# A change to a kernel

A Trainium2 kernel in Tile for eight cores. Each change is traced through the code before it is run; then its result is given, and at the end why.

## The inputs

From the reference program:

~~~python
D_MODEL = 1024
BATCH = 1
SEQ = 2048
DEPTH = 1
D_INNER = 2 * D_MODEL
ATTN_HEADS = 16
ATTN_HEAD_DIM = 64
D_ATTN = ATTN_HEADS * ATTN_HEAD_DIM
DILATED_PATTERNS = ((128, 1), (512, 4), (2048, 16))
ATTN_BLOCK = 128
D_SSM = D_INNER - D_ATTN
SSM_HEAD_DIM = 64
SSM_HEADS = D_SSM // SSM_HEAD_DIM
SSM_GROUPS = 2
D_STATE = 128
CONV_K = 4
CHUNK = 128
D_CONV = D_SSM + 2 * SSM_GROUPS * D_STATE
D_IN_PROJ = 4 * D_ATTN + D_SSM + D_CONV + SSM_HEADS
NORM_EPS = 1e-6
DT_MIN = 1e-3
DT_MAX = 1e-1
kernel_name = 'hymba_dilated_attn_mamba2_hybrid'
_drawn_inputs = setup_float32
def setup_float32(seed: int = 0) -> dict:
    key = jax.random.key(0)
    ks = jax.random.split(key, 12)
    f32 = jnp.float32
    x = jax.random.normal(ks[0], (BATCH, SEQ, D_MODEL), f32)
    norm_pre_w = 1.0 + 0.1 * jax.random.normal(ks[1], (DEPTH, D_MODEL), f32)
    w_in = jax.random.normal(ks[2], (DEPTH, D_MODEL, D_IN_PROJ), f32) * D_MODEL ** -0.5
    conv_w = jax.random.normal(ks[3], (DEPTH, CONV_K, D_CONV), f32) * CONV_K ** -0.5
    conv_b = 0.02 * jax.random.normal(ks[4], (DEPTH, D_CONV), f32)
    dt0 = jnp.exp(jax.random.uniform(ks[5], (DEPTH, SSM_HEADS), f32, math.log(DT_MIN), math.log(DT_MAX)))
    dt_bias = dt0 + jnp.log(-jnp.expm1(-dt0))
    a_log = jnp.log(jax.random.uniform(ks[6], (DEPTH, SSM_HEADS), f32, 1.0, 16.0))
    d_skip = 1.0 + 0.1 * jax.random.normal(ks[7], (DEPTH, SSM_HEADS), f32)
    ssm_norm_w = 1.0 + 0.1 * jax.random.normal(ks[8], (DEPTH, D_SSM), f32)
    w_out = jax.random.normal(ks[9], (DEPTH, D_INNER, D_MODEL), f32) * D_INNER ** -0.5
    norm_post_w = 1.0 + 0.1 * jax.random.normal(ks[10], (DEPTH, D_MODEL), f32)
    return {'x': x, 'norm_pre_w': norm_pre_w, 'w_in': w_in, 'conv_w': conv_w, 'conv_b': conv_b,
            'dt_bias': dt_bias, 'a_log': a_log, 'd_skip': d_skip, 'ssm_norm_w': ssm_norm_w,
            'w_out': w_out, 'norm_post_w': norm_post_w}
def setup_float32(seed=0):
    import zlib
    import numpy as np
    out = dict(_drawn_inputs(seed))
    spreads = {}
    factors = {'conv_b': 2.979}
    for name, (base, spread) in spreads.items():
        noise = np.random.default_rng([zlib.crc32(name.encode()), seed]).standard_normal(out[name].shape)
        drawn = base * np.exp(spread * noise) if base else spread * noise
        out[name] = __import__('jax').numpy.asarray(drawn.astype(out[name].dtype))
    for name, factor in factors.items():
        out[name] = (out[name] * factor).astype(out[name].dtype)
    return out
def setup_inputs():
    return {k: jnp.asarray(v).astype(jnp.bfloat16) for k, v in setup_float32(0).items()}
~~~

## The kernel

This version passes the check below. Lines that stand in the diff are not repeated here, as marked.

~~~python
import concourse.bass as bass
import concourse.tile as tile
from concourse import mybir
from concourse.kernels.custom_comms.mesh import (
    tile_mesh_allgather_device,
    tile_mesh_alltoall_device,
)
BF = mybir.dt.bfloat16
F32 = mybir.dt.float32
ACT = mybir.ActivationFunctionType
ALU = mybir.AluOpType
GROUPS = [list(range(8))]
S, D = 2048, 1024
NT = S // 128
NCH = S // 512
def input_shard_spec():
    return {}
def kernel(tc, ins, outs):
    nc = tc.nc
    x = ins["x"]
    w_in = ins["w_in"]
    out = outs[0]
    pid = nc.partition_id()
    grp = pid // 4
    with (
        tc.sbuf_pool(name="const", bufs=1) as cp,
        tc.sbuf_pool(name="big", bufs=1) as bp,
        tc.sbuf_pool(name="work", bufs=2) as wp,
        tc.psum_pool(name="ps", bufs=1) as pp,
    ):
        nc.scalar.preload_act_table_set("exp_and_others")
        def mm_bank():
            return pp.tile([128, 512], F32, name="mm", bufs=4)
        def tp_bank():
            return pp.tile([128, 8, 128], BF, name="tp", bufs=2)
        ident = cp.tile([128, 128], BF, name="ident")
        nc.gpsimd.memset(ident[:], 0.0)
        nc.gpsimd.affine_select(
            out=ident[:], in_=ident[:], pattern=[[-1, 128]], compare_op=ALU.not_equal, fill=1.0,
            base=0, channel_multiplier=1,
        )
        mhalf = cp.tile([128, 4], F32, name="mhalf")
        nc.gpsimd.memset(mhalf[:], -0.5)
        eps = cp.tile([128, 1], F32, name="eps")
        nc.gpsimd.memset(eps[:], 1e-6)
        eps4 = cp.tile([128, 1], F32, name="eps4")
# ... lines 47 to 53 stand in the diff
        WALL = bp.tile([128, 8, 8, 128], BF, name="wall", tag="wall")
        W = {nm: WALL[:, i] for i, nm in enumerate(WG)}
        xin = []
        def load_x(t):
            xt = wp.tile([128, D], BF, name="xt", tag="e1", bufs=4)
            nc.sync.dma_start(out=xt[:], in_=x[0, 128 * t : 128 * (t + 1), :])
            xin.append(xt)
        def load_w(nm):
            nc.sync.dma_start(
# ... lines 63 to 74 stand in the diff
            for k in range(8):
                nc.vector.tensor_scalar(
                    out=WALL[:, i : i + n, k, :], in0=WALL[:, i : i + n, k, :], scalar1=npwf[:, k : k + 1],
                    scalar2=None, op0=ALU.mult,
                )
        def make_u(t):
            junk = wp.tile([128, D], BF, name="junk", tag="e2")
            rt = rs[:, t : t + 1]
            nc.scalar.activation(junk[:], xin[t][:], ACT.Square, accum_out=ss[:, t : t + 1])
            nc.vector.tensor_scalar(
                out=rt, in0=ss[:, t : t + 1], scalar1=1.0 / D, scalar2=1e-6, op0=ALU.mult, op1=ALU.add
            )
            nc.gpsimd.tensor_tensor(out=rt, in0=rt, in1=mhalf[:, 0:1], op=ALU.pow)
            xs = wp.tile([128, D], BF, name="xs", tag="e3")
            nc.vector.tensor_scalar(out=xs[:], in0=xin[t][:], scalar1=rt, scalar2=None, op0=ALU.mult)
# ... lines 90 to 126 stand in the diff
        nc.gpsimd.memset(ones_f[:], 1.0)
        tri_b = cp.tile([128, 128], BF, name="tri_b")
        nc.gpsimd.affine_select(
            out=tri_b[:], in_=ones_b[:], pattern=[[1, 128]], compare_op=ALU.is_ge, fill=0.0,
            base=0, channel_multiplier=-1,
# ... lines 132 to 137 stand in the diff
            out=mb[:, 0:128], in_=mb[:, 0:128], pattern=[[1, 128]], compare_op=ALU.is_ge, fill=-1e30,
            base=0, channel_multiplier=-1,
        )
        nc.gpsimd.affine_select(
            out=mb[:, 128:256], in_=mb[:, 128:256], pattern=[[-1, 128]], compare_op=ALU.is_ge, fill=-1e30,
            base=0, channel_multiplier=1,
        )
        QK = bp.tile([128, 4, S], BF, name="QK", tag="QK")
        QA, QB, KA, KB = (QK[:, i] for i in range(4))
        nc.gpsimd.memset(KA[64:128, :], 1.0)
# ... lines 148 to 169 stand in the diff
        KH = (KA, KB)
        HR = (slice(0, 64), slice(64, 128))
        def toks(T, rows, p, blk, n=1):
            if p == 0:
                lo = 128 * (blk - n + 1)
                return T[rows, lo : lo + 128 * n]
            if p == 1:
                r, m = blk % 4, blk // 4
                lo = r + 512 * (m - n + 1)
                return T[rows, lo : lo + 4 * (128 * n - 1) + 1 : 4]
            return T[rows, blk : blk + 16 * 127 + 1 : 16]
        def has_prev(p, blk):
            return (p == 0 and blk > 0) or (p == 1 and blk >= 4)
        MX = cp.tile([128, 2, 3, 16], F32, name="MX")
        def pass1(p, blk):
            n = 2 if has_prev(p, blk) else 1
            for h in range(2):
                ps = mm_bank()
                nc.tensor.matmul(
                    ps[:, 0 : 128 * n], lhsT=toks(QH[h], HR[h], p, blk), rhs=toks(KH[h], HR[h], p, blk, n),
                    start=True, stop=True,
                )
                jk = wp.tile([128, 256], BF, name="mjunk")
                nc.vector.tensor_tensor_reduce(
                    out=jk[:, 0 : 128 * n], in0=ps[:, 0 : 128 * n], in1=mb[:, 256 - 128 * n : 256],
                    scale=1.0, scalar=-3e38, op0=ALU.add, op1=ALU.max, accum_out=MX[:, h, p, blk : blk + 1],
                )
        cv = {}
        for nm in ("x", "B", "C"):
# ... lines 199 to 300 stand in the diff
            return cp.tile([128, NT, 2], F32, name=name)
        dtr = t32("dtr")
        nc.vector.tensor_tensor(out=dtr[:], in0=dps[:, 0:32].rearrange("p (t h) -> p t h", h=2), in1=b2(dtb), op=ALU.add)
        dta = t32("dta")
        nc.vector.tensor_scalar(out=dta[:], in0=dtr[:], scalar1=-1.0, scalar2=None, op0=ALU.mult)
        nc.vector.tensor_tensor(out=dta[:], in0=dta[:], in1=dtr[:], op=ALU.min)
        nc.scalar.activation(dta[:], dta[:], ACT.Exp)
        nc.scalar.activation(dta[:], dta[:], ACT.Ln, bias=1.0)
        dt = t32("dt")
        nc.vector.scalar_tensor_tensor(out=dt[:], in0=dtr[:], scalar=0.0, in1=dta[:], op0=ALU.max, op1=ALU.add)
        aneg = cp.tile([128, 2], F32, name="aneg")
        nc.scalar.activation(aneg[:], alog[:], ACT.Exp)
        nc.vector.tensor_scalar(out=aneg[:], in0=aneg[:], scalar1=-1.0, scalar2=None, op0=ALU.mult)
        adt = t32("adt")
        nc.vector.tensor_tensor(out=adt[:], in0=dt[:], in1=b2(aneg), op=ALU.mult)
        ahi = cp.tile([128, NT, 2], BF, name="ahi")
        nc.vector.tensor_copy(out=ahi[:], in_=adt[:])
        alo = cp.tile([128, NT, 2], BF, name="alo")
        nc.vector.tensor_tensor(out=alo[:], in0=adt[:], in1=ahi[:], op=ALU.subtract)
        csp = mm_bank()
        adt_f = adt[:].rearrange("p t h -> p (t h)")
        nc.tensor.matmul(csp[:, 0:32], lhsT=tri_f[:], rhs=adt_f, start=True, stop=True)
        nc.tensor.matmul(csp[:, 32:64], lhsT=ones_f[:], rhs=adt_f, start=True, stop=True)
        ncs = t32("ncs")
        nc.vector.tensor_scalar(
            out=ncs[:].rearrange("p t h -> p (t h)"), in0=csp[:, 0:32], scalar1=-1.0, scalar2=None, op0=ALU.mult
        )
        cdec = t32("cdec")
        nc.scalar.activation(cdec[:].rearrange("p t h -> p (t h)"), csp[:, 32:64], ACT.Exp)
        wst = t32("wst")
        nc.vector.tensor_tensor(
            out=wst[:].rearrange("p t h -> p (t h)"), in0=csp[:, 32:64], in1=ncs[:].rearrange("p t h -> p (t h)"), op=ALU.add
# ... lines 333 to 359 stand in the diff
            cbp = mm_bank()
            for j in range(4):
                t = slice(512 * c + 128 * j, 512 * c + 128 * (j + 1))
                nc.tensor.matmul(
                    cbp[:, 128 * j : 128 * (j + 1)], lhsT=cv["B"][:, t], rhs=cv["C"][:, t], start=True, stop=True
                )
            cb = wp.tile([128, 512], BF, name="cb", tag="cb")
            nc.vector.tensor_tensor(
                out=cb[:].rearrange("p (j l) -> p j l", j=4), in0=cbp[:].rearrange("p (j l) -> p j l", j=4),
                in1=tri_b[:].unsqueeze(1).to_broadcast([128, 4, 128]), op=ALU.mult,
            )
            wl, cse = [], []
            for h in range(2):
                sg = mm_bank()
                for j in range(4):
                    t = 4 * c + j
                    o = sg[:, 128 * j : 128 * (j + 1)]
                    nc.tensor.matmul(
                        o, lhsT=ahi[:, t, h : h + 1].to_broadcast([128, 128]), rhs=tri_b[:], start=True, stop=False
                    )
                    nc.tensor.matmul(
                        o, lhsT=alo[:, t, h : h + 1].to_broadcast([128, 128]), rhs=tri_b[:], start=False, stop=True
                    )
                L = wp.tile([128, 512], F32, name="L", tag="e4", bufs=3)
                for j in range(4):
                    t = 4 * c + j
                    nc.vector.tensor_scalar(
                        out=L[:, 128 * j : 128 * (j + 1)], in0=sg[:, 128 * j : 128 * (j + 1)],
                        scalar1=ncs[:, t, h : h + 1], scalar2=0.0, op0=ALU.add, op1=ALU.min,
                    )
# ... lines 390 to 398 stand in the diff
            stp = mm_bank()
            for j in range(4):
                t = 4 * c + j
                nc.tensor.matmul(
# ... lines 403 to 409 stand in the diff
                nc.vector.tensor_copy(out=prev[:], in_=hst[:])
                for h in range(2):
                    o = yp[:, 128 * j + 64 * h : 128 * j + 64 * (h + 1)]
                    nc.tensor.matmul(o, lhsT=wl[h][:, 128 * j : 128 * (j + 1)], rhs=XD[:, t, h, :], start=True, stop=False)
                    nc.tensor.matmul(
                        o, lhsT=cse[h][:, 128 * j : 128 * (j + 1)], rhs=prev[:, 64 * h : 64 * (h + 1)], start=False, stop=True
                    )
                for h in range(2):
                    hs = slice(64 * h, 64 * (h + 1))
                    nc.vector.scalar_tensor_tensor(
                        out=hst[:, hs], in0=hst[:, hs], scalar=cdec[:, t, h : h + 1],
                        in1=stp[:, 128 * j + 64 * h : 128 * j + 64 * (h + 1)], op0=ALU.mult, op1=ALU.add,
                    )
            y = wp.tile([128, 512], BF, name="y", tag="cacc")
            nc.vector.tensor_tensor(
                out=y[:], in0=yp[:], in1=XS[:, 4 * c : 4 * c + 4].rearrange("p t h d -> p (t h d)"), op=ALU.add
            )
            nc.vector.tensor_tensor(
                out=y[:], in0=y[:], in1=SZ[:, 4 * c : 4 * c + 4, :].rearrange("p t d -> p (t d)"), op=ALU.mult
            )
            tp = tp_bank()
# ... lines 431 to 436 stand in the diff
            for h in range(2):
                o = pp.tile([128, 512], F32, name="o", bufs=2)
                first = [True]
                def pv(kind_p, blk, pt, oap):
                    nc.tensor.matmul(
                        oap, lhsT=VV[h][:, kind_p, blk, :], rhs=pt, start=first[0], stop=False, skip_group_check=True
                    )
                    first[0] = False
                def stage(p, prev):
                    sp = mm_bank()
                    pt = wp.tile([128, 512], BF, name="pt", bufs=4)
                    if p < 2:
                        jobs = []
                        for j in range(4):
                            qb = 4 * c + j
                            kb = qb - (1 if p == 0 else 4) if prev else qb
                            if kb >= 0:
                                jobs.append((j, qb, kb))
                        if not jobs:
                            return
                        for j, qb, kb in jobs:
                            nc.tensor.matmul(
                                sp[:, 128 * j : 128 * (j + 1)], lhsT=toks(KH[h], KR[h], p, kb), rhs=toks(QH[h], KR[h], p, qb),
                                start=True, stop=True,
                            )
                        j0 = jobs[0][0]
                        nj = 4 - j0
# ... lines 464 to 474 stand in the diff
                    else:
                        for r in range(16):
                            lo = r + 512 * c
                            nc.tensor.matmul(
                                sp[:, 32 * r : 32 * (r + 1)], lhsT=toks(KH[h], KR[h], 2, r),
                                rhs=QH[h][KR[h], lo : lo + 16 * 31 + 1 : 16], start=True, stop=True,
# ... lines 481 to 490 stand in the diff
                stage(0, True)
                stage(1, False)
                stage(1, True)
# ... lines 494 to 501 stand in the diff
            for h in range(2):
                nc.vector.tensor_tensor(
# ... lines 504 to 515 stand in the diff
            nc.vector.tensor_scalar(
# ... lines 517 to 548 stand in the diff
            for hf in range(2):
                nc.scalar.activation(jo[:], op[hf][:], ACT.Square, accum_out=so[:, hf : hf + 1])
            nc.vector.tensor_tensor(out=so[:, 2:3], in0=so[:, 0:1], in1=so[:, 1:2], op=ALU.add)
            nc.scalar.activation(so[:, 3:4], so[:, 2:3], ACT.Ln, bias=eps[:], scale=1.0 / D)
            nc.scalar.activation(so[:, 3:4], so[:, 3:4], ACT.Exp, scale=-0.5)
            hid = wp.tile([128, D], BF, name="hid", tag="e1", bufs=4)
            nc.sync.dma_start(out=hid[:], in_=x[0, bass.ds(1024 * i + pid * 128, 128), :])
            res = wp.tile([128, D], BF, name="res", tag="e1", bufs=4)
            for hf in range(2):
                sl = slice(512 * hf, 512 * (hf + 1))
                tmp = wp.tile([128, 512], F32, name="otmp", tag="e3")
                nc.vector.scalar_tensor_tensor(
                    out=tmp[:], in0=op[hf][:], scalar=so[:, 3:4], in1=wpost[:, sl], op0=ALU.mult, op1=ALU.mult
                )
                nc.vector.tensor_tensor(out=res[:, sl], in0=tmp[:], in1=hid[:, sl], op=ALU.add)
            allo = ALLO[i][:]
            tile_mesh_allgather_device(tc, allo, res[:], "R p f -> S p R f", replica_groups=GROUPS)
            nc.sync.dma_start(
# ... lines 567 to 580 stand in the diff
~~~

## The check

Each version is built for the chip and then run in the instruction-level simulator with its race detector on. The run must end, and the outputs must be finite and agree with the reference within bounds. A version can fail by a data race, a semaphore race, a deadlock, NaN or inf, wrong values, a read of memory that it has not written, or a refusal by the build. The simulator fills memory that was never written with NaN and refuses most reads of bytes that still belong to an earlier tile. Tile gives a tile its slot at its first write; tiles of one tag take their slots in the order in which the code first writes them, while other ready work may be reordered; a deadlock over slots is found when the kernel is built.

## Change 1, to the kernel above

~~~diff
--- before.py
+++ after.py
@@ -47,7 +47,7 @@
         nc.gpsimd.memset(eps4[:], 4e-6)
         lnh = cp.tile([128, 1], F32, name="lnh")
         nc.gpsimd.memset(lnh[:], -0.6931471805599453)
-        WG = ["q", "k", "v", "x", "B", "C", "g", "z"]
+        WG = ["q", "k", "B", "C", "v", "x", "g", "z"]
         WOFF = {nm: 1024 * i + pid * 128 for i, nm in enumerate(["q", "k", "v", "g", "z", "x"])}
         WOFF["B"] = 6144 + grp * 128
         WOFF["C"] = 6400 + grp * 128
@@ -63,12 +63,13 @@
                 out=W[nm], in_=w_in[0, :, bass.ds(WOFF[nm], 128)].rearrange("(k p) c -> p k c", p=128)
             )
         npw = cp.tile([128, 8], BF, name="npw")
-        nc.scalar.dma_start(out=npw[:], in_=ins["norm_pre_w"][0, :].rearrange("(k p) -> p k", p=128))
+        for t in range(4):
+            load_x(t)
+        nc.sync.dma_start(out=npw[:], in_=ins["norm_pre_w"][0, :].rearrange("(k p) -> p k", p=128))
         npwf = cp.tile([128, 8], F32, name="npwf")
         nc.vector.tensor_copy(out=npwf[:], in_=npw[:])
-        for t in range(4):
-            load_x(t)
-        uT = bp.tile([128, 8, S], BF, name="uT", tag="uT")
+        uT = bp.tile([128, 8, 4 + S], BF, name="uT", tag="uT")
+        nc.vector.memset(uT[:, :, 0:4], 0.0)
         rs = cp.tile([128, NT], F32, name="rs")
         ss = cp.tile([128, NT], F32, name="ss")
         def fold_w(i, n):
@@ -90,37 +91,47 @@
             tp = tp_bank()
             for k in range(8):
                 nc.tensor.transpose(tp[:, k, :], xs[:, 128 * k : 128 * (k + 1)], ident[:])
-            nc.vector.tensor_copy(out=uT[:, :, 128 * t : 128 * (t + 1)], in_=tp[:])
-        for i in range(4):
-            load_w(WG[2 * i])
-            load_w(WG[2 * i + 1])
+            nc.vector.tensor_copy(out=uT[:, :, 4 + 128 * t : 4 + 128 * (t + 1)], in_=tp[:])
         wdt = cp.tile([128, 8, 2], BF, name="wdt")
+        load_w("q")
+        load_w("k")
+        make_u(0)
+        make_u(1)
+        fold_w(0, 2)
+        make_u(2)
+        make_u(3)
+        nc.sync.dma_start(
+            out=wdt[:], in_=w_in[0, :, bass.ds(6656 + pid * 2, 2)].rearrange("(k p) c -> p k c", p=128)
+        )
+        for t in range(4, 10):
+            load_x(t)
+        load_w("B")
+        load_w("C")
+        for t in range(10, NT):
+            load_x(t)
+        for nm in ("v", "x", "g", "z"):
+            load_w(nm)
         def bcast_row(name, ap, n):
             t = cp.tile([128, n], BF, name=name)
-            nc.scalar.dma_start(out=t[:], in_=ap.partition_broadcast(128))
+            nc.sync.dma_start(out=t[:], in_=ap.partition_broadcast(128))
             return t
         cw = {}
-        for nm, off in (("x", pid * 128), ("B", 1024 + grp * 128), ("C", 1280 + grp * 128)):
+        for nm, off in (("B", 1024 + grp * 128), ("C", 1280 + grp * 128), ("x", pid * 128)):
             t = cp.tile([128, 5], BF, name=f"cwb_{nm}")
-            nc.gpsimd.dma_start(
+            nc.sync.dma_start(
                 out=t[:, 0:4], in_=ins["conv_w"][0, :, bass.ds(off, 128)].rearrange("k c -> c k")
             )
-            nc.gpsimd.dma_start(
+            nc.sync.dma_start(
                 out=t[:, 4:5], in_=ins["conv_b"][0, bass.ds(off, 128)].rearrange("(c o) -> c o", o=1)
             )
             tf = cp.tile([128, 5], F32, name=f"cwf_{nm}")
             cw[nm] = (t, tf)
-        nc.gpsimd.dma_start(
-            out=wdt[:], in_=w_in[0, :, bass.ds(6656 + pid * 2, 2)].rearrange("(k p) c -> p k c", p=128)
-        )
         dtb = bcast_row("dtb", ins["dt_bias"][0, bass.ds(pid * 2, 2)], 2)
         alog = bcast_row("alog", ins["a_log"][0, bass.ds(pid * 2, 2)], 2)
         dsk = bcast_row("dsk", ins["d_skip"][0, bass.ds(pid * 2, 2)], 2)
         wpost = bcast_row("wpost", ins["norm_post_w"][0, :], D)
         snw = cp.tile([128, 8], BF, name="snw")
-        nc.scalar.dma_start(out=snw[:], in_=ins["ssm_norm_w"][0, :].rearrange("(k p) -> p k", p=128))
-        for t in range(4, NT):
-            load_x(t)
+        nc.sync.dma_start(out=snw[:], in_=ins["ssm_norm_w"][0, :].rearrange("(k p) -> p k", p=128))
         ones_b = cp.tile([128, 128], BF, name="ones_b")
         nc.gpsimd.memset(ones_b[:], 1.0)
         ones_f = cp.tile([128, 128], F32, name="ones_f")
@@ -132,6 +143,16 @@
         )
         tri_f = cp.tile([128, 128], F32, name="tri_f")
         nc.gpsimd.tensor_copy(out=tri_f[:], in_=tri_b[:])
+        big = cp.tile([128, 128], BF, name="big")
+        nc.gpsimd.memset(big[:], 3e38)
+        mko = cp.tile([128, 128], BF, name="mko")
+        nc.gpsimd.affine_select(
+            out=mko[:], in_=big[:], pattern=[[1, 128]], compare_op=ALU.is_ge, fill=0.0, base=0, channel_multiplier=-1,
+        )
+        mkp = cp.tile([128, 128], BF, name="mkp")
+        nc.gpsimd.affine_select(
+            out=mkp[:], in_=big[:], pattern=[[-1, 128]], compare_op=ALU.is_ge, fill=0.0, base=0, channel_multiplier=1,
+        )
         mb = cp.tile([128, 256], F32, name="mb")
         nc.gpsimd.memset(mb[:], 0.0)
         nc.gpsimd.affine_select(
@@ -148,22 +169,21 @@
         nc.gpsimd.memset(KB[0:64, :], 0.0)
         nc.gpsimd.memset(KB[0:1, :], 1.0)
         nc.gpsimd.memset(QB[0:64, :], 0.0)
-        VT = bp.tile([128, S], BF, name="VT", tag="VT")
+        VT = bp.tile([128, S], BF, name="VT")
         SG = bp.tile([128, S], BF, name="SG")
         SZ = bp.tile([128, NT, 128], BF, name="SZ")
-        raw = {}
-        for nm in ("x", "B", "C"):
-            raw[nm] = bp.tile([128, 4 + S], BF, name=f"raw_{nm}", tag=f"raw_{nm}")
-            nc.gpsimd.memset(raw[nm][:, 0:4], 0.0)
+        rawx = bp.tile([128, 4 + S], BF, name="raw_x", tag="raw_x")
+        nc.gpsimd.memset(rawx[:, 0:4], 0.0)
         def silu2(dst, src, scale):
             e = wp.tile([128, 512], BF, name="silu_e", tag="th", bufs=2)
-            nc.scalar.activation(e[:], src, ACT.Tanh, scale=scale)
+            ins = nc.scalar.activation(e[:], src, ACT.Tanh, scale=scale)
             nc.vector.scalar_tensor_tensor(out=dst, in0=e[:], scalar=1.0, in1=src, op0=ALU.add, op1=ALU.mult)
+            return ins
         def proj(nm, c):
             ps = mm_bank()
             for k in range(8):
                 nc.tensor.matmul(
-                    ps[:], lhsT=W[nm][:, k, :], rhs=uT[:, k, 512 * c : 512 * (c + 1)], start=k == 0, stop=k == 7
+                    ps[:], lhsT=W[nm][:, k, :], rhs=uT[:, k, 4 + 512 * c : 4 + 512 * (c + 1)], start=k == 0, stop=k == 7
                 )
             return ps
         QH = (QA, QB)
@@ -199,102 +219,70 @@
             cv[nm] = bp.tile([128, S], BF, name=f"cv_{nm}")
             t, f = cw[nm]
             nc.vector.tensor_scalar(out=f[:], in0=t[:], scalar1=0.5, scalar2=None, op0=ALU.mult)
-        def conv(nm, c):
+        def conv(nm, src, o, dst):
             f = cw[nm][1]
             acc = wp.tile([128, 512], BF, name="cacc", tag="cacc")
-            o = 4 + 512 * c
             nc.vector.tensor_scalar(
-                out=acc[:], in0=raw[nm][:, o - 3 : o - 3 + 512], scalar1=f[:, 0:1], scalar2=f[:, 4:5],
+                out=acc[:], in0=src[:, o - 3 : o - 3 + 512], scalar1=f[:, 0:1], scalar2=f[:, 4:5],
                 op0=ALU.mult, op1=ALU.add,
             )
             for k in range(1, 4):
                 nc.vector.scalar_tensor_tensor(
-                    out=acc[:], in0=raw[nm][:, o - 3 + k : o - 3 + k + 512], scalar=f[:, k : k + 1], in1=acc[:],
+                    out=acc[:], in0=src[:, o - 3 + k : o - 3 + k + 512], scalar=f[:, k : k + 1], in1=acc[:],
                     op0=ALU.mult, op1=ALU.add,
                 )
-            silu2(cv[nm][:, 512 * c : 512 * (c + 1)], acc[:], 1.0)
+            return silu2(dst, acc[:], 1.0)
         dps = pp.tile([128, 512], F32, name="o", bufs=2)
+        def ut_tile(k, t):
+            return uT[:, k, 4 + 128 * t : 4 + 128 * (t + 1)]
         for c in range(NCH):
             cs = slice(512 * c, 512 * (c + 1))
-            for t in range(4 * c, 4 * c + 4):
-                make_u(t)
-            if c == 0:
-                fold_w(0, 2)
             ps = proj("q", c)
             nc.scalar.mul(QA[0:64, cs], ps[0:64, :], 0.125)
             nc.scalar.mul(QB[64:128, cs], ps[64:128, :], 0.125)
             ps = proj("k", c)
             nc.scalar.copy(KA[0:64, cs], ps[0:64, :])
             nc.vector.tensor_copy(out=KB[64:128, cs], in_=ps[64:128, :])
-            for j in range(4):
-                pass1(0, 4 * c + j)
-                pass1(1, 4 * c + j)
             if c == 0:
-                fold_w(2, 6)
                 nc.vector.tensor_tensor(
                     out=wdt[:], in0=wdt[:], in1=npw[:].unsqueeze(2).to_broadcast([128, 8, 2]), op=ALU.mult
                 )
-            ps = proj("v", c)
-            nc.scalar.copy(VT[:, cs], ps[:])
-            for nm in ("x", "B", "C"):
-                ps = proj(nm, c)
-                nc.scalar.copy(raw[nm][:, 4 + 512 * c : 4 + 512 * (c + 1)], ps[:])
-                conv(nm, c)
-            ps = proj("g", c)
-            silu2(SG[:, cs], ps[:], 0.5)
-            ps = mm_bank()
-            for j in range(4):
-                t = 4 * c + j
-                for k in range(8):
-                    nc.tensor.matmul(
-                        ps[:, 128 * j : 128 * (j + 1)], lhsT=uT[:, k, 128 * t : 128 * (t + 1)], rhs=W["z"][:, k, :],
-                        start=k == 0, stop=k == 7,
-                    )
-            silu2(SZ[:, 4 * c : 4 * c + 4, :].rearrange("p a b -> p (a b)"), ps[:], 0.5)
             for t in range(4 * c, 4 * c + 4):
                 for k in range(8):
                     nc.tensor.matmul(
-                        dps[:, 2 * t : 2 * t + 2], lhsT=uT[:, k, 128 * t : 128 * (t + 1)], rhs=wdt[:, k, :],
-                        start=k == 0, stop=k == 7,
-                    )
-        for blk in range(16):
-            pass1(2, blk)
-        MXb = cp.tile([128, 96], BF, name="MXb")
-        nc.vector.tensor_copy(out=MXb[:], in_=MX[:].rearrange("q h p b -> q (h p b)"))
-        mtp = tp_bank()
-        nc.tensor.transpose(mtp[0:96, 0, :], MXb[:], ident[:])
-        MR = cp.tile([96, 128], BF, name="MR")
-        nc.vector.tensor_copy(out=MR[:], in_=mtp[0:96, 0, :])
-        ROWS = bp.tile([128, 3, S], BF, name="ROWS", tag="rows")
-        nc.gpsimd.memset(ROWS[0:65], 0.0)
-        for h, prt in ((0, 64), (1, 0)):
-            nc.sync.dma_start(
-                out=ROWS[prt : prt + 1, :, :].rearrange("o p (b q) -> o (p b) q", q=128),
-                in_=MR[48 * h : 48 * (h + 1), :],
-            )
-        mj = bp.tile([128, S], F32, name="mj", tag="mj")
-        nc.vector.tensor_tensor(
-            out=mj[0:65, :].rearrange("o (m q r) -> o m r q", m=4, q=128, r=4),
-            in0=ROWS[0:65, 0, :].rearrange("o (m q r) -> o m r q", m=4, q=128, r=4),
-            in1=ROWS[0:65, 1, :].rearrange("o (m r q) -> o m r q", m=4, q=128, r=4),
-            op=ALU.max,
-        )
-        mjv = mj[0:65, :].rearrange("o (q r) -> o r q", r=16)
-        nc.vector.tensor_tensor(
-            out=mjv, in0=mjv, in1=ROWS[0:65, 2, :].rearrange("o (r q) -> o r q", r=16), op=ALU.max
-        )
-        nc.vector.tensor_scalar(out=QA[64:65, :], in0=mj[64:65, :], scalar1=-1.0, scalar2=None, op0=ALU.mult)
-        nc.vector.tensor_scalar(out=QB[0:1, :], in0=mj[0:1, :], scalar1=-1.0, scalar2=None, op0=ALU.mult)
-        VV = [bp.tile([128, 3, 16, 128], BF, name=f"V{h}") for h in range(2)]
-        nc.gpsimd.memset(VV[0][:, :, :, 64:128], 1.0)
-        nc.gpsimd.memset(VV[1][:, :, :, 0:64], 1.0)
-        for p in range(3):
-            for b8 in range(2):
-                tp = tp_bank()
-                for j in range(8):
-                    nc.tensor.transpose(tp[:, j, :], toks(VT, slice(0, 128), p, 8 * b8 + j), ident[:])
-                nc.vector.tensor_copy(out=VV[0][:, p, 8 * b8 : 8 * b8 + 8, 0:64], in_=tp[:, :, 0:64])
-                nc.scalar.copy(VV[1][:, p, 8 * b8 : 8 * b8 + 8, 64:128], tp[:, :, 64:128])
+                        dps[:, 2 * t : 2 * t + 2], lhsT=ut_tile(k, t), rhs=wdt[:, k, :], start=k == 0, stop=k == 7,
+                    )
+            if c + 1 < NCH:
+                for t in range(4 * c + 4, 4 * c + 8):
+                    make_u(t)
+            for j in range(4):
+                pass1(0, 4 * c + j)
+        fold_w(2, 2)
+        qrt = pid % 4
+        uq = bp.tile([128, 8, 516], BF, name="uq", tag="bc")
+        nc.vector.tensor_copy(out=uq[:], in_=uT[:, :, bass.ds(qrt * 512, 516)])
+        BCS = bp.tile([128, 2, 512], BF, name="BCS")
+        for i, nm in enumerate(("B", "C")):
+            ps = mm_bank()
+            for k in range(8):
+                nc.tensor.matmul(ps[:], lhsT=W[nm][:, k, :], rhs=uq[:, k, 4:516], start=k == 0, stop=k == 7)
+            ph = mm_bank()
+            for k in range(8):
+                nc.tensor.matmul(ph[:, 0:4], lhsT=W[nm][:, k, :], rhs=uq[:, k, 0:4], start=k == 0, stop=k == 7)
+            rb = wp.tile([128, 516], BF, name="rawbc")
+            nc.scalar.copy(rb[:, 0:4], ph[:, 0:4])
+            nc.scalar.copy(rb[:, 4:516], ps[:])
+            conv(nm, rb, 4, BCS[:, i, :])
+        BCR = bp.tile([128, 8, 2, 512], BF, name="BCR", tag="bc")
+        tile_mesh_allgather_device(
+            tc, BCR[:].rearrange("p r k t -> p r (k t)"), BCS[:].rearrange("p k t -> p (k t)"),
+            "R p f -> S p R f", replica_groups=GROUPS,
+        )
+        for i, nm in enumerate(("B", "C")):
+            nc.vector.tensor_copy(
+                out=cv[nm][:].rearrange("p (r t) -> p r t", r=4), in_=BCR[:, bass.ds(grp * 4, 4), i, :]
+            )
+        fold_w(4, 4)
         def b2(t):
             return t[:].unsqueeze(1).to_broadcast([128, NT, 2])
         def t32(name):
@@ -333,27 +321,31 @@
         )
         nc.scalar.activation(wst[:], wst[:], ACT.Exp)
         nc.vector.tensor_tensor(out=wst[:], in0=wst[:], in1=dt[:], op=ALU.mult)
-        XT = bp.tile([128, NT, 128], BF, name="XT", tag="raw_x")
-        BT = bp.tile([128, NT, 128], BF, name="BT", tag="raw_B")
-        for nm, dst in (("x", XT), ("B", BT)):
-            for b8 in range(2):
-                tp = tp_bank()
-                for j in range(8):
-                    t = 8 * b8 + j
-                    nc.tensor.transpose(tp[:, j, :], cv[nm][:, 128 * t : 128 * (t + 1)], ident[:])
-                nc.scalar.copy(dst[:, 8 * b8 : 8 * b8 + 8, :], tp[:])
-        X3 = bp.tile([128, 3, NT, 2, 64], BF, name="X3", tag="rows")
+        XT = bp.tile([128, NT, 128], BF, name="XT")
+        BT = bp.tile([128, NT, 128], BF, name="BT")
+        X3 = bp.tile([128, 3, NT, 2, 64], BF, name="X3")
         XD, XW, XS = X3[:, 0], X3[:, 1], X3[:, 2]
-        XT4 = XT[:].rearrange("p t (h d) -> p t h d", h=2)
-        nc.vector.tensor_tensor(out=XD, in0=XT4, in1=dt[:].unsqueeze(3).to_broadcast([128, NT, 2, 64]), op=ALU.mult)
-        nc.vector.tensor_tensor(out=XW, in0=XT4, in1=wst[:].unsqueeze(3).to_broadcast([128, NT, 2, 64]), op=ALU.mult)
-        dsk4 = dsk[:].unsqueeze(1).unsqueeze(3).to_broadcast([128, NT, 2, 64])
-        nc.vector.tensor_tensor(out=XS, in0=XT4, in1=dsk4, op=ALU.mult)
-        MIX = [bp.tile([128, 8, 2, 128], BF, name=f"mix{i}", tag=("VT", "mix1")[i]) for i in range(2)]
-        RCVT = bp.tile([128, 2, 8, 2, 128], BF, name="rcv", tag="mj")
-        RCV = [RCVT[:, 0], RCVT[:, 1]]
+        def tok_major(c):
+            t4 = slice(4 * c, 4 * c + 4)
+            tp = tp_bank()
+            for i, nm in enumerate(("x", "B")):
+                for j in range(4):
+                    t = 4 * c + j
+                    nc.tensor.transpose(tp[:, 4 * i + j, :], cv[nm][:, 128 * t : 128 * (t + 1)], ident[:])
+            nc.scalar.copy(XT[:, t4, :], tp[:, 0:4, :])
+            nc.scalar.copy(BT[:, t4, :], tp[:, 4:8, :])
+            XT4 = XT[:, t4].rearrange("p t (h d) -> p t h d", h=2)
+            bc = [128, 4, 2, 64]
+            nc.vector.tensor_tensor(out=XD[:, t4], in0=XT4, in1=dt[:, t4].unsqueeze(3).to_broadcast(bc), op=ALU.mult)
+            nc.vector.tensor_tensor(out=XW[:, t4], in0=XT4, in1=wst[:, t4].unsqueeze(3).to_broadcast(bc), op=ALU.mult)
+            nc.gpsimd.tensor_tensor(
+                out=XS[:, t4], in0=XT4, in1=dsk[:].unsqueeze(1).unsqueeze(3).to_broadcast(bc), op=ALU.mult
+            )
+        MIXA = bp.tile([128, 2, 8, 128], BF, name="mixa")
+        MIXS = bp.tile([128, 8, 2, 128], BF, name="mixs")
         def mix_dst(c, kind):
-            return MIX[c // 2][:, 4 * (c % 2) : 4 * (c % 2) + 4, kind, :]
+            d4 = slice(4 * (c % 2), 4 * (c % 2) + 4)
+            return MIXS[:, d4, c // 2, :] if kind else MIXA[:, c // 2, d4, :]
         hst = cp.tile([128, 128], F32, name="hst")
         nc.gpsimd.memset(hst[:], 0.0)
         def ssd_chunk(c):
@@ -390,9 +382,9 @@
                 nc.scalar.activation(L[:], L[:], ACT.Exp)
                 ec = wp.tile([128, 512], BF, name="ec")
                 nc.scalar.activation(ec[:], sg[:], ACT.Exp)
-                w = wp.tile([128, 512], BF, name="wdec", bufs=4)
+                w = wp.tile([128, 512], BF, name="wdec", bufs=3)
                 nc.vector.tensor_tensor(out=w[:], in0=cb[:], in1=L[:], op=ALU.mult)
-                ce = wp.tile([128, 512], BF, name="ce", bufs=4)
+                ce = wp.tile([128, 512], BF, name="ce", bufs=3)
                 nc.vector.tensor_tensor(out=ce[:], in0=cv["C"][:, 512 * c : 512 * (c + 1)], in1=ec[:], op=ALU.mult)
                 wl.append(w)
                 cse.append(ce)
@@ -403,7 +395,7 @@
                     stp[:, 128 * j : 128 * (j + 1)], lhsT=BT[:, t, :],
                     rhs=XW[:, t, :, :].rearrange("p h d -> p (h d)"), start=True, stop=True,
                 )
-            yp = mm_bank()
+            yp = pp.tile([128, 512], F32, name="o", bufs=2)
             for j in range(4):
                 t = 4 * c + j
                 prev = wp.tile([128, 128], BF, name="prev", bufs=3)
@@ -431,6 +423,83 @@
             for j in range(4):
                 nc.tensor.transpose(tp[:, j, :], y[:, 128 * j : 128 * (j + 1)], ident[:])
             nc.scalar.copy(mix_dst(c, 1), tp[:, 0:4, :])
+        def joint_max():
+            MXb = cp.tile([128, 96], BF, name="MXb")
+            nc.vector.tensor_copy(out=MXb[:], in_=MX[:].rearrange("q h p b -> q (h p b)"))
+            mtp = tp_bank()
+            nc.tensor.transpose(mtp[0:96, 0, :], MXb[:], ident[:])
+            MR = cp.tile([96, 128], BF, name="MR")
+            nc.vector.tensor_copy(out=MR[:], in_=mtp[0:96, 0, :])
+            ROWS = bp.tile([128, 3, S], BF, name="ROWS", tag="bc")
+            nc.gpsimd.memset(ROWS[0:65], 0.0)
+            for h, prt in ((0, 64), (1, 0)):
+                nc.sync.dma_start(
+                    out=ROWS[prt : prt + 1, :, :].rearrange("o p (b q) -> o (p b) q", q=128),
+                    in_=MR[48 * h : 48 * (h + 1), :],
+                )
+            mj = bp.tile([128, S], BF, name="mj", tag="mj")
+            nc.vector.tensor_tensor(
+                out=mj[0:65, :].rearrange("o (m q r) -> o m r q", m=4, q=128, r=4),
+                in0=ROWS[0:65, 0, :].rearrange("o (m q r) -> o m r q", m=4, q=128, r=4),
+                in1=ROWS[0:65, 1, :].rearrange("o (m r q) -> o m r q", m=4, q=128, r=4),
+                op=ALU.max,
+            )
+            mjv = mj[0:65, :].rearrange("o (q r) -> o r q", r=16)
+            nc.vector.tensor_tensor(
+                out=mjv, in0=mjv, in1=ROWS[0:65, 2, :].rearrange("o (r q) -> o r q", r=16), op=ALU.max
+            )
+            nc.vector.tensor_scalar(out=QA[64:65, :], in0=mj[64:65, :], scalar1=-1.0, scalar2=None, op0=ALU.mult)
+            nc.vector.tensor_scalar(out=QB[0:1, :], in0=mj[0:1, :], scalar1=-1.0, scalar2=None, op0=ALU.mult)
+        VV = [bp.tile([128, 3, 16, 128], BF, name=f"V{h}") for h in range(2)]
+        nc.gpsimd.memset(VV[0][:, :, :, 64:128], 1.0)
+        nc.gpsimd.memset(VV[1][:, :, :, 0:64], 1.0)
+        def v_blocks():
+            for p in range(3):
+                for b8 in range(2):
+                    tp = tp_bank()
+                    for j in range(8):
+                        nc.tensor.transpose(tp[:, j, :], toks(VT, slice(0, 128), p, 8 * b8 + j), ident[:])
+                    nc.vector.tensor_copy(out=VV[0][:, p, 8 * b8 : 8 * b8 + 8, 0:64], in_=tp[:, :, 0:64])
+                    nc.scalar.copy(VV[1][:, p, 8 * b8 : 8 * b8 + 8, 64:128], tp[:, :, 64:128])
+        holder = {}
+        def load_wout():
+            wout = bp.tile([128, 16, D], BF, name="wout", tag="uT")
+            for k4 in range(4):
+                nc.sync.dma_start(
+                    out=wout[:, 4 * k4 : 4 * k4 + 4, :],
+                    in_=ins["w_out"][0, 512 * k4 : 512 * (k4 + 1), :].rearrange("(k p) c -> p k c", p=128),
+                )
+            holder["wout"] = wout
+        for c in range(NCH):
+            cs = slice(512 * c, 512 * (c + 1))
+            ps = proj("v", c)
+            nc.scalar.copy(VT[:, cs], ps[:])
+            for j in range(4):
+                pass1(1, 4 * c + j)
+            ps = proj("x", c)
+            nc.scalar.copy(rawx[:, 4 + 512 * c : 4 + 512 * (c + 1)], ps[:])
+            conv("x", rawx, 4 + 512 * c, cv["x"][:, cs])
+            for j in range(4):
+                pass1(2, 4 * c + j)
+            ps = proj("g", c)
+            silu2(SG[:, cs], ps[:], 0.5)
+            ps = mm_bank()
+            for j in range(4):
+                t = 4 * c + j
+                for k in range(8):
+                    nc.tensor.matmul(
+                        ps[:, 128 * j : 128 * (j + 1)], lhsT=ut_tile(k, t), rhs=W["z"][:, k, :],
+                        start=k == 0, stop=k == 7,
+                    )
+            last_tanh = silu2(SZ[:, 4 * c : 4 * c + 4, :].rearrange("p a b -> p (a b)"), ps[:], 0.5)
+            if c == NCH - 1:
+                with tc.issue_after(last_tanh.ins):
+                    pre = nc.scalar.preload_act_table_set("natural_log_exp_and_others")
+                joint_max()
+                v_blocks()
+                load_wout()
+            tok_major(c)
+            ssd_chunk(c)
         KR = (slice(0, 65), slice(0, 128))
         def attn_chunk(c):
             ops = []
@@ -464,11 +533,8 @@
                         lo = 128 * j0
                         nc.scalar.activation(pt[:, lo:512], sp[:, lo:512], ACT.Exp)
                         v = pt[:, lo:512].rearrange("p (j q) -> p j q", q=128)
-                        sgn = -1 if prev else 1
-                        nc.gpsimd.affine_select(
-                            out=v, in_=v, pattern=[[0, nj], [sgn, 128]], compare_op=ALU.is_ge, fill=0.0,
-                            base=0, channel_multiplier=-sgn,
-                        )
+                        mk = (mkp if prev else mko)[:].unsqueeze(1).to_broadcast([128, nj, 128])
+                        nc.vector.tensor_tensor(out=v, in0=v, in1=mk, op=ALU.min)
                         for j, qb, kb in jobs:
                             oap = o[:, 128 * j : 128 * (j + 1)] if p == 0 else o[:, j : j + 4 * 127 + 1 : 4]
                             pv(p, kb, pt[:, 128 * j : 128 * (j + 1)], oap)
@@ -481,10 +547,8 @@
                             )
                         nc.scalar.activation(pt[:], sp[:], ACT.Exp)
                         v = pt[:].rearrange("p (r q) -> p r q", q=32)
-                        nc.gpsimd.affine_select(
-                            out=v, in_=v, pattern=[[0, 16], [1, 32]], compare_op=ALU.is_ge, fill=0.0,
-                            base=32 * c, channel_multiplier=-1,
-                        )
+                        mk = mko[:, 32 * c : 32 * (c + 1)].unsqueeze(1).to_broadcast([128, 16, 32])
+                        nc.vector.tensor_tensor(out=v, in0=v, in1=mk, op=ALU.min)
                         for r in range(16):
                             pv(2, r, pt[:, 32 * r : 32 * (r + 1)], o[:, r : r + 16 * 31 + 1 : 16])
                 stage(0, False)
@@ -494,8 +558,9 @@
                 stage(2, False)
                 ops.append(o)
             rl = wp.tile([128, 512], F32, name="rl", tag="e4", bufs=3)
-            nc.scalar.activation(rl[0:64, :], ops[0][64:128, :], ACT.Ln)
-            nc.scalar.activation(rl[64:128, :], ops[1][0:64, :], ACT.Ln)
+            with tc.issue_after(pre.ins):
+                nc.scalar.activation(rl[0:64, :], ops[0][64:128, :], ACT.Ln)
+                nc.scalar.activation(rl[64:128, :], ops[1][0:64, :], ACT.Ln)
             nc.scalar.activation(rl[:], rl[:], ACT.Exp, scale=-1.0, bias=lnh[:])
             nc.vector.tensor_tensor(out=rl[:], in0=rl[:], in1=SG[:, 512 * c : 512 * (c + 1)], op=ALU.mult)
             dst = mix_dst(c, 0)
@@ -504,12 +569,7 @@
                     out=dst[HR[h]], in0=ops[h][HR[h], :].rearrange("p (a b) -> p a b", a=4),
                     in1=rl[HR[h], :].rearrange("p (a b) -> p a b", a=4), op=ALU.mult,
                 )
-        wout = bp.tile([128, 16, D], BF, name="wout", tag="uT")
-        for k4 in range(4):
-            nc.sync.dma_start(
-                out=wout[:, 4 * k4 : 4 * k4 + 4, :],
-                in_=ins["w_out"][0, 512 * k4 : 512 * (k4 + 1), :].rearrange("(k p) c -> p k c", p=128),
-            )
+        wout = holder["wout"]
         snwf = cp.tile([128, 8], F32, name="snwf")
         nc.vector.tensor_copy(out=snwf[:], in_=snw[:])
         for k in range(8):
@@ -517,32 +577,46 @@
                 out=wout[:, 8 + k, :], in0=wout[:, 8 + k, :], scalar1=snwf[:, k : k + 1], scalar2=None, op0=ALU.mult
             )
         ALLO = [bp.tile([128, 8, D], BF, name=f"allo{i}", tag=tg) for i, tg in enumerate(("wall", "QK"))]
-        def finish_half(i):
-            rcv = RCV[i]
-            sq = wp.tile([128, 8, 128], BF, name="sq", tag="e2")
-            nc.vector.tensor_tensor(out=sq[:], in0=rcv[:, :, 1, :], in1=rcv[:, :, 1, :], op=ALU.mult)
+        RCV = bp.tile([128, 2, 8, 128], BF, name="rcv", tag="mj")
+        YR = bp.tile([128, 8, 2, 128], BF, name="yr", tag="raw_x")
+        def ssm_exchange():
+            tile_mesh_alltoall_device(
+                tc, YR[:].rearrange("p r i t -> p r (i t)"), MIXS[:].rearrange("p r i t -> p r (i t)"),
+                replica_groups=GROUPS,
+            )
+        def ssm_norm():
+            sq = bp.tile([128, 8, 256], BF, name="sq", tag="bc")
+            yf = YR[:].rearrange("p r i t -> p r (i t)")
+            nc.vector.tensor_tensor(out=sq[:], in0=yf, in1=yf, op=ALU.mult)
             nps = mm_bank()
             for g in range(2):
                 for j in range(4):
                     nc.tensor.matmul(
-                        nps[:, 128 * g : 128 * (g + 1)], lhsT=ones_b[:], rhs=sq[:, 4 * g + j, :], start=j == 0, stop=j == 3
-                    )
-            rg = wp.tile([128, 256], F32, name="rg")
-            nc.scalar.activation(rg[:], nps[:, 0:256], ACT.Ln, bias=eps4[:], scale=1.0 / 512)
-            rgb = wp.tile([128, 2, 128], BF, name="rgb")
+                        nps[:, 256 * g : 256 * (g + 1)], lhsT=ones_b[:], rhs=sq[:, 4 * g + j, :], start=j == 0, stop=j == 3
+                    )
+            rg = wp.tile([128, 512], F32, name="rg", tag="e4", bufs=3)
+            with tc.issue_after(pre.ins):
+                nc.scalar.activation(rg[:], nps[:], ACT.Ln, bias=eps4[:], scale=1.0 / 512)
+            rgb = wp.tile([128, 2, 256], BF, name="rgb", tag="cb")
             nc.scalar.activation(rgb[:].rearrange("p a b -> p (a b)"), rg[:], ACT.Exp, scale=-0.5)
-            yn = wp.tile([128, 8, 128], BF, name="yn", tag="e3")
             for g in range(2):
                 nc.vector.tensor_tensor(
-                    out=yn[:, 4 * g : 4 * g + 4, :], in0=rcv[:, 4 * g : 4 * g + 4, 1, :],
-                    in1=rgb[:, g : g + 1, :].to_broadcast([128, 4, 128]), op=ALU.mult,
-                )
+                    out=yf[:, 4 * g : 4 * g + 4, :], in0=yf[:, 4 * g : 4 * g + 4, :],
+                    in1=rgb[:, g : g + 1, :].to_broadcast([128, 4, 256]), op=ALU.mult,
+                )
+        def finish_half(i):
             op = [mm_bank() for _ in range(2)]
             for hf in range(2):
-                for k in range(16):
-                    lh = rcv[:, k, 0, :] if k < 8 else yn[:, k - 8, :]
-                    nc.tensor.matmul(
-                        op[hf][:], lhsT=lh, rhs=wout[:, k, 512 * hf : 512 * (hf + 1)], start=k == 0, stop=k == 15
+                for k in range(8):
+                    nc.tensor.matmul(
+                        op[hf][:], lhsT=YR[:, k, i, :], rhs=wout[:, 8 + k, 512 * hf : 512 * (hf + 1)],
+                        start=k == 0, stop=False,
+                    )
+            for hf in range(2):
+                for k in range(8):
+                    nc.tensor.matmul(
+                        op[hf][:], lhsT=RCV[:, i, k, :], rhs=wout[:, k, 512 * hf : 512 * (hf + 1)],
+                        start=False, stop=k == 7,
                     )
             so = wp.tile([128, 4], F32, name="so")
             jo = wp.tile([128, 512], BF, name="jo", tag="cb")
@@ -567,14 +641,14 @@
                 out=out[0, 1024 * i : 1024 * (i + 1), :].rearrange("(r p) f -> p r f", p=128), in_=allo
             )
         def a2a(i):
-            tile_mesh_alltoall_device(
-                tc, RCV[i].rearrange("p r k t -> p r (k t)"), MIX[i][:].rearrange("p r k t -> p r (k t)"),
-                replica_groups=GROUPS,
-            )
-        for i in range(2):
-            for c in (2 * i, 2 * i + 1):
-                ssd_chunk(c)
-                attn_chunk(c)
-            a2a(i)
-        for i in range(2):
-            finish_half(i)
+            tile_mesh_alltoall_device(tc, RCV[:, i], MIXA[:, i], replica_groups=GROUPS)
+        ssm_exchange()
+        attn_chunk(0)
+        attn_chunk(1)
+        a2a(0)
+        ssm_norm()
+        attn_chunk(2)
+        finish_half(0)
+        attn_chunk(3)
+        a2a(1)
+        finish_half(1)
~~~

### Trace

1. Hunks in order.
- `WG` reordered to q,k,B,C,v,x,g,z, which changes the `WALL` indices.
- `npw` moves to the sync queue; `uT` becomes [128,8,2052] with columns 0:4 zeroed.
- Loads are reordered: `make_u(0..3)` is hoisted, and the gpsimd and scalar DMAs go to sync.
- New `big`, `mko`, `mkp`. `VT` loses its shared tag, and only `rawx` remains of the raw tiles.
- `conv` takes a source and an offset. B and C are computed for a quarter of the tokens and allgathered through tag `bc`.
- `XT`, `BT`, `X3` get their own space; `tok_major` works per chunk; `MIXA`/`MIXS` replace `MIX`.
- `yp` moves to PSUM tag `o`; `wdec` and `ce` drop to 3 buffers.
- `joint_max`, `v_blocks`, `load_wout` move into the last trip. The table preload is ordered by `issue_after`.
- The attention masks become a vector `min`. The SSM exchange and norm are split from the attention a2a, and the tail is reordered.

2. Weights. `W` enumerates `WG`, so q=0, k=1, B=2, C=3, v..z=4..7. `fold_w(0,2)`, `fold_w(2,2)` and `fold_w(4,4)` cover each index once, each before its `proj`. `wdt` is scaled at c==0, before the first `dps` matmul. Consistent.

3. Can the sync queue lock up over `e1` (4 slots)? `load_x(4)` reuses xt0, read by `make_u(0)`, which the code places earlier. `load_x(8)` needs `make_u(4)` in trip c=0. That trip needs q, k, `npw`, `wdt` and xt4..7, all issued earlier. `load_x(12)` needs `make_u(8)` in trip 1, which rests on xt8 and chunk 1. B and C are first needed after the loop. No cycle: each load waits only on work fed by loads issued before it.

4. Offsets in `uT`. Token s sits at column 4+s; `make_u`, `proj` and `ut_tile` all add 4. `uT[:, :, bass.ds(qrt * 512, 516)]` ends at 1536+516=2052 for qrt=3, the tile's width. For qrt=0 the four halo columns are the memset zeros, and the projection has no bias, so `rb[:, 0:4]` is 0. `conv(nm, rb, 4, ...)` reads 1..513 up to 4..516. All columns are written by the two scalar copies.

5. Gather. Core r computes group r//4, quarter r%4, with weights at `grp * 128`. `BCR[:, bass.ds(grp * 4, 4), i, :]` picks the four cores of its own group in quarter order into `cv`. The call's shapes, [128,8,1024] and [128,1024], equal those of the output allgather. The dynamic operands step one row in dim 0 and have a register-held offset in the free dim only, so they are legal in form.

6. Tag `bc`: uq (8256 B), BCR (16384), ROWS (12288), sq (4096). First writes come in that order. The last reads are the B/C matmuls, the two `cv` copies, and the `mj` ops, each before the next tile's first write. `raw_x`: YR 4096 within 4104, after the last x conv. `mj`: mj and RCV are 4096 each. `uT`: wout 32768 within 32832, loaded after the last z matmul. `wall` and `QK` go to ALLO after their last readers.

7. PSUM: mm 4, tp 2, o 2, eight banks. `dps` is read by `dtr` before any `yp`. The `yp` tiles end before attention takes two `o` tiles. In `finish_half` op[0] and op[1] lie in different banks, so the second group's start clears nothing of the first. In `nps`, group 0 has stopped before group 1 starts; the Trainium skill's PSUM page says such a start clears bits, not data.

8. Maxima. `pass1(0)` runs in the first loop, after chunk c of Q and K. `pass1(1)` and `pass1(2)` run in the second loop, with QK complete. All 96 columns of `MX` are written before `joint_max` in the last trip, after `pass1(2, 15)`. QA row 64 and QB row 0 are written before `attn_chunk(0)`.

9. Masks. `mko` keeps col − partition ≥ 0, as the old sgn=1 select did; `mkp` keeps partition − col ≥ 0. For p=2, `mko[:, 32 * c : ...]` tests 32c+q−p ≥ 0, as the old base did. Kept exponentials stay far below 3e38; masked ones become min(positive, 0)=0. 3e38 is finite in bf16.

10. Mix layout. Block 4c+j goes to core 4(c%2)+j, half c//2. `MIXS[:, d4, c // 2, :]` and `MIXA[:, c // 2, d4, :]` agree with `YR[:, k, i, :]` and `RCV[:, i, k, :]`. The norm sums four cores over 256 tokens into 256 columns per group, with `scale=1.0 / 512`. Right.

11. Names. `ins` in `silu2` is local. `pre` and `holder["wout"]` are set at c==3, before `attn_chunk` and the tail read them. The edges from `issue_after` point to earlier scalar instructions.

12. Is there space? bp: 16384+32832+16384+12288+4128+12288+16384+2048+8192+12288+8192+4096+24576=170080. wp: 44928. cp: 8736. The sum is 223744 B, against about 207550 before. Active size is 229376, so 5632 remain. The Trainium skill's SBUF page puts usable space at ≈208 KiB after a 16 KiB scratch, which this exceeds by about 10,800.

13. That scratch is the SWDGE descriptor ring. The earlier code had `nc.gpsimd.dma_start`; after the change no printed line issues a DMA from gpsimd. The printed lines do not show whether the builder still reserves it. This place is not closed by any line, and it is the main doubt.

14. Weighing. Order, slots, banks, shapes and arithmetic all close. The riskiest new access is the peers' write into BCR over uq's slot. It closes on the B/C matmuls being traced before `tile_mesh_allgather_device`, with Tile releasing the slot after them. The one way to fail that remains is a refusal for space. The sum fits the physical partition, so a pass is forecast, narrowly.

Verdict before the run: it passes the check (chance of passing: 57 in 100).

### Result

The version was refused by the build.

~~~text
ValueError: Not enough space for pool "work" with 43.875 kb per partition, max_allocated=0 in MemoryType.SB. There was 33.21875 kb per partition left
Pool allocated at kernel.py:34
~~~

## Trying a fix

Step 12 found it: its 44928 B for the work pool is the message's 43.875 kb, against 33.21875 kb (34016 B) left. The limit is the one with the scratch taken off, so step 13's doubt decides. A repair must free at least 10912 B, here by sharing dead slots.

~~~diff
--- before.py
+++ after.py
@@ -170,5 +170,5 @@
         nc.gpsimd.memset(KB[0:1, :], 1.0)
         nc.gpsimd.memset(QB[0:64, :], 0.0)
-        VT = bp.tile([128, S], BF, name="VT")
+        VT = bp.tile([128, S], BF, name="VT", tag="VT")
         SG = bp.tile([128, S], BF, name="SG")
         SZ = bp.tile([128, NT, 128], BF, name="SZ")
@@ -270,5 +270,5 @@
             for k in range(8):
                 nc.tensor.matmul(ph[:, 0:4], lhsT=W[nm][:, k, :], rhs=uq[:, k, 0:4], start=k == 0, stop=k == 7)
-            rb = wp.tile([128, 516], BF, name="rawbc")
+            rb = wp.tile([128, 516], BF, name="rawbc", tag="e2")
             nc.scalar.copy(rb[:, 0:4], ph[:, 0:4])
             nc.scalar.copy(rb[:, 4:516], ps[:])
@@ -322,5 +322,4 @@
         nc.scalar.activation(wst[:], wst[:], ACT.Exp)
         nc.vector.tensor_tensor(out=wst[:], in0=wst[:], in1=dt[:], op=ALU.mult)
-        XT = bp.tile([128, NT, 128], BF, name="XT")
         BT = bp.tile([128, NT, 128], BF, name="BT")
         X3 = bp.tile([128, 3, NT, 2, 64], BF, name="X3")
@@ -328,4 +327,5 @@
         def tok_major(c):
             t4 = slice(4 * c, 4 * c + 4)
+            XT = wp.tile([128, 4, 128], BF, name="XT", tag="th", bufs=2)
             tp = tp_bank()
             for i, nm in enumerate(("x", "B")):
@@ -333,7 +333,7 @@
                     t = 4 * c + j
                     nc.tensor.transpose(tp[:, 4 * i + j, :], cv[nm][:, 128 * t : 128 * (t + 1)], ident[:])
-            nc.scalar.copy(XT[:, t4, :], tp[:, 0:4, :])
+            nc.scalar.copy(XT[:], tp[:, 0:4, :])
             nc.scalar.copy(BT[:, t4, :], tp[:, 4:8, :])
-            XT4 = XT[:, t4].rearrange("p t (h d) -> p t h d", h=2)
+            XT4 = XT[:].rearrange("p t (h d) -> p t h d", h=2)
             bc = [128, 4, 2, 64]
             nc.vector.tensor_tensor(out=XD[:, t4], in0=XT4, in1=dt[:, t4].unsqueeze(3).to_broadcast(bc), op=ALU.mult)
@@ -342,5 +342,5 @@
                 out=XS[:, t4], in0=XT4, in1=dsk[:].unsqueeze(1).unsqueeze(3).to_broadcast(bc), op=ALU.mult
             )
-        MIXA = bp.tile([128, 2, 8, 128], BF, name="mixa")
+        MIXA = bp.tile([128, 2, 8, 128], BF, name="mixa", tag="VT")
         MIXS = bp.tile([128, 8, 2, 128], BF, name="mixs")
         def mix_dst(c, kind):
@@ -383,5 +383,5 @@
                 ec = wp.tile([128, 512], BF, name="ec")
                 nc.scalar.activation(ec[:], sg[:], ACT.Exp)
-                w = wp.tile([128, 512], BF, name="wdec", bufs=3)
+                w = wp.tile([128, 512], BF, name="wdec", tag="wdec", bufs=4)
                 nc.vector.tensor_tensor(out=w[:], in0=cb[:], in1=L[:], op=ALU.mult)
                 ce = wp.tile([128, 512], BF, name="ce", bufs=3)
@@ -514,5 +514,5 @@
                 def stage(p, prev):
                     sp = mm_bank()
-                    pt = wp.tile([128, 512], BF, name="pt", bufs=4)
+                    pt = wp.tile([128, 512], BF, name="pt", tag="wdec", bufs=4)
                     if p < 2:
                         jobs = []
~~~

The big pool gives back 8192 B (XT, MIXA), leaving 42208 B; the work pool falls by 2112 B (rawbc) and 3072 B (pt with wdec) to 39744 B. That fits with 2464 B over. Each shared slot's earlier tile is last read before the later one's first write in code order, so no slot cycle is expected. The main risk is a fault hidden behind the refusal: the new gather into BCR, the table ordering by issue_after, or the reordered exchanges. Chance of passing: 66 in 100.

The patched version passed the check.

The run confirms that the freed 13376 B are enough and that no second fault lay behind the refusal; the patched version was not run on a chip. The patch cures the shortage. It gives up the separate space of `XT`, now two chunk-sized slots shared with `silu_e`, and that of `MIXA`, which waits for `VT`; `rawbc` now shares the `e2` slots, and `pt` those of `wdec`. No run tested each sharing alone.

## Why change 1 failed

The deciding rule is capacity: the Trainium skill's SBUF page subtracts a 16 KiB DMA scratch from the 224 KiB of a partition, and all pools open at the same time must together fit in the rest. Before the change, at about 207550 B, they did: `XT` and `BT` shared the raw tags, `X3` shared `rows` with `ROWS`, and `mix0` shared `VT`. The change grew `big` by 18432 B net.

On a chip. The build refuses this version, so no program exists and nothing reaches a chip.

The trace in hindsight. Steps 13 and 14 went wrong, although step 12 had the deciding sum. Step 13 doubted the scratch because "no printed line issues a DMA from gpsimd", and step 14 weighed the sum against the whole 229376 B: "The sum fits the physical partition, so a pass is forecast". Nothing printed ties the reserve to whether a kernel issues such a DMA; the skill page lists it as a fixed subtraction. The message confirms it: with the full 224 KiB, over 49 KiB would have been left and `work` would fit.

The 8736 for `const` agrees with the message to within about 160 B against the ≈208 KiB limit; that alters nothing. The old total was under the limit by only some 5.4 KB, so a net growth of about 16190 B (18432 B in `big` and 768 B in `const`, less 3008 B in `work`) could not fit. The trace's other steps named no fault, and the pass of the patched version, at about 210370 B by the same count, showed no second one.

To carry over. When a change gives tiles their own tags or adds gather buffers, add up all SBUF pools open at the same time per partition and compare with the ≈208 KiB that the skill page calls usable on trn2, not with 224 KiB, even where no DMA from gpsimd is printed.
